# A change to a kernel

A Trainium2 kernel in raw Bass. Each change is traced through the code before it is run; then its result is given, and at the end why.

## The inputs

From the reference program:

~~~python
D_MODEL = 2048
BATCH = 1
SEQ = 256
DEPTH = 1
SSM_WIDTH = D_MODEL // 2
SSM_GROUP = 16
SSM_GROUPS = SSM_WIDTH // SSM_GROUP
SSM_STATE = 64
ATTN_WIDTH = D_MODEL - SSM_WIDTH
HEAD_DIM = 128
N_HEADS = ATTN_WIDTH // HEAD_DIM
DILATED_BRANCHES = ((128, 1), (512, 4), (2048, 16))
FFN_HIDDEN = ((8 * D_MODEL + 3 * 256 - 1) // (3 * 256)) * 256
IN_PROJ_WIDTH = SSM_WIDTH + 3 * ATTN_WIDTH
N_MOD = 6
DT_MIN = 1e-3
DT_MAX = 1e-1
NORM_EPS = 1e-6
MASK_VALUE = -1e30
CHUNK = 64
N_META = 16
D_MIX = D_MODEL
D_POOL = D_MIX // 2
POOL_WINDOWS = (2, 4, 8, 16)
N_POOL_GROUPS = len(POOL_WINDOWS)
POOL_GROUP = D_POOL // N_POOL_GROUPS
D_ATT = D_MIX - D_POOL
N_HEADS_2 = D_ATT // HEAD_DIM
D_IN = D_POOL + 3 * D_ATT + N_HEADS_2
D_FF = ((8 * D_MODEL // 3 + 255) // 256) * 256
Q_BLOCK = 128
EPS = 1e-6
_drawn_inputs = setup_inputs
def setup_inputs(seed=0):
    out = dict(first_inputs(seed))
    for name, value in second_inputs(seed + 1).items():
        if name != "x":
            out[name + "_2"] = value
    return out
def setup_inputs(seed=0):
    import zlib
    import numpy as np
    out = dict(_drawn_inputs(seed))
    spreads = {}
    factors = {'norm1_w': 8.0,
     'ssm_a_re': 64.0,
     'ssm_a_im': 64.0,
     'ssm_log_dt': 64.0,
     'ssm_b_re': 64.0,
     'ssm_b_im': 64.0,
     'ssm_c_re': 64.0,
     'ssm_c_im': 64.0,
     'q_norm_w': 8.0,
     'k_norm_w': 8.0,
     'norm2_w': 8.0,
     'ffn1_norm_2': 11.368,
     'q_norm_2': 128.667,
     'k_norm_2': 101.287,
     'ffn2_norm_2': 10.932,
     'mix_norm_2': 4.001,
     'b_forget_2': 33.024,
     'pool_scale_2': 8.0}
    for name, (base, spread) in spreads.items():
        noise = np.random.default_rng([zlib.crc32(name.encode()), seed]).standard_normal(out[name].shape)
        drawn = base * np.exp(spread * noise) if base else spread * noise
        out[name] = __import__('jax').numpy.asarray(drawn.astype(out[name].dtype))
    for name, factor in factors.items():
        out[name] = (out[name] * factor).astype(out[name].dtype)
    return out
~~~

## The kernel

This version passes the check below. Parts that the changes do not touch are left out, as marked.

~~~python
from contextlib import ExitStack
import numpy as np
import concourse.bass as bass
from concourse import mybir
F32 = mybir.dt.float32
F32R = mybir.dt.float32r
ALU = mybir.AluOpType
ACT = mybir.ActivationFunctionType
AX_X = mybir.AxisListType.X
P = 128
D = 2048
KT = D // P
QUADS = KT // 4
SEQ = 256
META = 16
T = META + SEQ
HALFW = D // 2
HEADS = HALFW // P
FF = 5632
GROUP = 512
CK = 4
RING = 4
PARTS = (4, 4, 3)
# ... lines 24 to 28 left out
EPS = 1e-6
# ... lines 30 to 35 left out
SEQ_COLS = slice(META, T)
V_C, V_N1, V_N2, V_F1, V_MIX, V_F2, V_D, V_PS, V_QK = 0, 16, 32, 48, 64, 80, 96, 104, 112
V_ROWS = 116
SHIFT1, SCALE1, GATE1, SHIFT2, SCALE2, GATE2 = 0, 16, 32, 48, 64, 80
C_IDENT, C_ONES, C_ONEHOT, C_END = 0, 128, 256, 256 + HEADS * HEADS
def constants():
    ident = np.eye(P, dtype=np.float32)
    onehot = np.tile(np.eye(HEADS, dtype=np.float32).reshape(1, -1), (P, 1))
    const = np.concatenate([ident, np.ones((P, P), np.float32), onehot], axis=1)
    steps = np.tile(np.arange(SEQ, dtype=np.float32), (P, 1))
    sel = np.zeros((HEADS, HEADS, P), np.float32)
# ... lines 47 to 52 stand in the diff
        d = q - k
        m = ((d >= 0) & (d <= 128)).astype(np.float32)
# ... lines 55 to 57 left out
        dist.append(np.where(m > 0, d, 1e36).astype(np.float32))
        k2 = np.arange(META + P * (qt + 1))[None]
# ... lines 60 to 66 stand in the diff
        self.name, self.iters, self.groups, self.cpg, self.order = name, iters, groups, cpg, order
        self.body = len(order)
        self.per = {k: order.count(k) for k in "SV"}
        self.n0 = tally["n"]
        self.before = {k: tally[k] for k in "SV"}
# ... lines 72 to 85 left out
    def add(name, iters, groups, cpg, order=None):
        ph.append(Phase(tally, name, iters, groups, cpg, order or "S" * (groups * cpg)))
    def ffn(name):
        for i, groups in enumerate(PARTS):
# ... lines 90 to 104 left out
def build(nc, a, out):
    phases = plan()
    byname = {p.name: p for p in phases}
    order = {p.name: i for i, p in enumerate(phases)}
    stack = ExitStack()
    with stack:
# ... lines 111 to 114 left out
        def at(name, shape, dt=F32, offset=None):
            n = 4 * int(np.prod(shape[1:]))
            if offset is None:
                offset = cursor[0]
                cursor[0] += (n + 63) // 64 * 64
                assert cursor[0] <= base + slab_bytes, (name, cursor[0] - base, slab_bytes)
            return nc.alloc_sbuf_tensor_at(name, shape, dt, offset=offset)
# ... lines 122 to 127 left out
        act_hi = at("act_hi", [P, KT, T], F32R)
        act_lo = at("act_lo", [P, KT, T], F32R)
# ... lines 130 to 136 left out
        proj = at("proj", [P, 32, T])
# ... lines 138 to 142 left out
        vecs = at("vecs", [P, V_ROWS])
        mod = at("mod", [P, 96])
        bada = at("bada", [P, 96])
        gain = at("gain", [P, KT])
# ... lines 147 to 152 stand in the diff
            return const[:, C_ONEHOT + HEADS * h:C_ONEHOT + HEADS * (h + 1)]
        xin = at("xin", [P, 2, D], offset=hid_at)
        metain = at("metain", [META, D], offset=hid_at + 16384)
# ... lines 156 to 165 left out
        def over(which, name, shape, dt=F32):
# ... lines 167 to 204 left out
        sel = over("m", "sel", [HEADS, HEADS, P])
        sel_r = at("sel_r", [HEADS, HEADS, P], F32R, offset=area["m"][0] - 4 * HEADS * P)
        vt_at = area["m"][0]
        vt = over("m", "vt", [P, 3, HEADS, P])
        vt2 = at("vt2", [P, 3, 4, P], offset=vt_at)
        win2 = at("win2", [P, 2, 2, T], offset=vt_at + 4 * 3 * 4 * P)
        lg = over("m", "lg", [P, 2, T])
        ex = over("m", "ex", [P, 2, T])
        pn = over("m", "pn", [P, 2, T])
        pt = over("m", "pt", [P, 2, 3 * P])
        area["m"][0] += 256
        rq = at("rq", [HEADS, 5, T], offset=ssq_at)
        rq2 = at("rq2", [HEADS, 4, T], offset=ssq_at)
        rq2_r = at("rq2_r", [HEADS, 4, T], F32R, offset=ssq_at)
        proj_r = at("proj_r", [P, 32, T], F32R, offset=proj_at)
        head_sq = at("head_sq", [P, 4, T], offset=proj_at)
# ... lines 221 to 227 stand in the diff
        fg_r = at("fg_r", [HEADS, 4, T], F32R, offset=fg_at)
        bf = over("m", "bf", [HEADS, 1])
        cq = over("m", "cq", [P, 2, HEADS])
        sq = at("sq", [P, 2, T])
        ps = stack.enter_context(nc.psum_tensor("ps", [P, 8, 512], F32))
        def sem(name):
            return stack.enter_context(nc.semaphore(name))
# ... lines 235 to 237 left out
        bank_free = [sem("bank_free_a"), sem("bank_free_b")]
# ... lines 239 to 244 left out
        const_in, vec_in, x_in, mix_in = sem("const_in"), sem("vec_in"), sem("x_in"), sem("mix_in")
        x_t, vec_t, vec_copied, cond_ready, mod_ready = sem("x_t"), sem("vec_t"), sem("vec_copied"), sem("cond_ready"), sem("mod_ready")
        res_in, acc_step, mod_sum, mod_read = (sem(n) for n in ("res_in", "acc_step", "mod_sum", "mod_read"))
        par_t, c_turned, c_ready = (sem(n) for n in ("par_t", "c_turned", "c_ready"))
        e_mul, e_pow, e_slot, c_mul, c_pow, c_slot = (sem(n) for n in ("e_mul", "e_pow", "e_slot", "c_mul", "c_pow", "c_slot"))
        bt_ps, bt_ready, k_ps, t_ready, s_ready, y_mm = (sem(n) for n in ("bt_ps", "bt_ready", "k_ps", "t_ready", "s_ready", "y_mm"))
        fr_step, fr_ready, tab_step, tab_ready, dec_ready, dd_ready = (sem(n) for n in (
            "fr_step", "fr_ready", "tab_step", "tab_ready", "dec_ready", "dd_ready"))
# ... lines 253 to 258 stand in the diff
        pre_act, pre_pool, par_ready, inverse = sem("pre_act"), sem("pre_pool"), sem("par_ready"), sem("inverse")
        gelu_done, y_split, pool_zero = sem("gelu_done"), sem("y_split"), sem("pool_zero")
        wf_split, wf_in = sem("wf_split"), sem("wf_in")
        tile_done, tile_free = sem("tile_done"), sem("tile_free")
        heads_squared, heads_summed, heads_read, heads_root, heads_rstd, heads_spread, heads_normed = (sem(n) for n in (
            "heads_squared", "heads_summed", "heads_read", "heads_root", "heads_rstd", "heads_spread", "heads_normed"))
        sel_turned = sem("sel_turned")
        fg_mm, fg_step, cq_t, cq_ready = sem("fg_mm"), sem("fg_step"), sem("cq_t"), sem("cq_ready")
        pooled, pmm, pm_val, pm_hi, pm_free = sem("pooled"), sem("pmm"), sem("pm_val"), sem("pm_hi"), sem("pm_free")
# ... lines 268 to 273 left out
        def source(name):
# ... lines 275 to 279 left out
            if name in ("w_in", "w_out", "w_in_2", "w_out_2"):
                w = rows(a[name][0], 0, D)
                first = GATE1 if name == "w_in" else SCALE2
# ... lines 283 to 287 left out
            h0 = GROUP * sum(PARTS[:part])
# ... lines 289 to 304 left out
        def stream(sp, name, head=True, rest=True):
# ... lines 306 to 354 left out
        def gather(pe, acc, bank_, col):
            for m in range(4):
                mm = pe.matmul(ps[:, bank_, col + m:col + m + 1], acc[:, P * m:P * m + P], ones[:, 0:1], start=True, stop=True,
                               skip_group_check=True)
# ... lines 359 to 411 left out
        def group_index(p, it, g):
            return 1 + p.g0 // 2 + g // 2 + it * (p.groups // 2)
# ... lines 414 to 421 left out
        def products(pe, name, hi, lo, cols, ready, norm=None, beside=None, within=None):
# ... lines 423 to 457 left out
        def link(eng, which, ins):
            s = {"dve": dve_link, "act": act_link, "pool": pool_link}[which]
            linked[which] += 1
            ins.then_inc(s, 1)
            eng.wait_ge(s, linked[which])
# ... lines 463 to 472 left out
        def norm_act(act, name, shift=None):
# ... lines 474 to 476 left out
            if shift is not None:
                n = {"norm1": 0, "norm2": 1}[name]
                for q in range(QUADS):
                    v = (val, sig)[q % 2]
                    act.wait_ge(norm_val, QUADS * i + q + 1)
                    for t in range(4):
                        ins = act.activation(v[:, t, :], v[:, t, :], ACT.Identity,
                                             bias=mod[:, shift + 4 * q + t:shift + 4 * q + t + 1])
# ... lines 485 to 493 left out
        def norm_dve(dve, name, weight, w0, shift, second):
# ... lines 495 to 498 left out
            def scaled(q):
# ... lines 500 to 502 left out
                for t in range(4):
                    k = 4 * q + t
                    ins = dve.scalar_tensor_tensor(out=v[:, t, :], in0=res[:, k, :], scalar=weight[:, w0 + k:w0 + k + 1],
# ... lines 506 to 542 left out
        def next_lo(dve, name, q):
            dve.wait_ge(next_hi_ready, QUADS * list(LATER).index(name) + q + 1)
            for t in range(4):
                k = 4 * q + t
                ins = dve.scalar_tensor_tensor(out=into(name)[1][:, k, :], in0=res[:, k, :], scalar=vecs[:, LATER[name] + k:LATER[name] + k + 1],
# ... lines 548 to 563 left out
        def scaled_out(dve, p, it, g):
            group_done(dve, p, it, g)
            cols = slice(0, T)
            dst = proj[:, 4 * g:4 * g + 4, cols] if isinstance(it, int) and it == 0 else \
# ... lines 568 to 571 left out
        def copy_out(act, p, it, g):
# ... lines 573 to 575 left out
            if it == 0:
                for t in range(4):
                    for j in range(STEP):
                        ins = act.activation(proj[32 * j:32 * j + 32, 4 * g:4 * g + 4, step_cols(t)],
                                             src[32 * t:32 * t + 32, :, j:SEQ:STEP], ACT.Copy)
# ... lines 581 to 586 stand in the diff
        FFNS = ("ffn1", "ffn2", "ffn3")
        def hid0(p):
# ... lines 589 to 636 left out
        def add_dve(scale):
            def evac(dve, p, it, g):
# ... lines 639 to 641 left out
                for m in range(4):
# ... lines 643 to 646 left out
                    ins = dve.scalar_tensor_tensor(out=r, in0=ps[:, 4 * (g % 2) + m, 0:n], scalar=s, in1=r,
# ... lines 648 to 706 left out
        SSM_IN = 16 * 8
        BLOCKS = SSM_TILES // 4
        BASE = 5
# ... lines 710 to 909 left out
        def ssm_act(act, m):
            if m == 3:
                act.wait_ge(pool_zero, 2)
                act.wait_ge(pre_pool, PRE_STEPS)
                e_slots(act, 0)
            i, slot = ssm_turn(m, 1)
            if slot == 0 and i < BLOCKS:
                act.wait_ge(bt_ps, i + 1)
                if i:
                    act.wait_ge(s_ready, i)
                act.activation(bt[:, :, :, :].rearrange("p r t n -> p r (t n)"), ps[:, 5:7, :], ACT.Copy).then_inc(bt_ready, 1)
            if slot == 1:
                if i < BLOCKS:
                    tables(act, i)
                if i:
                    act.wait_ge(k_ps, i)
                    if i >= 2:
                        act.wait_ge(y_mm, i - 1)
                    k_ = ps[0:32, 5, :].rearrange("p (t q) -> p t q", t=4)
                    for j in range(STEP):
                        ins = act.activation(tt[32 * j:32 * j + 32, :, 32 * j:P], k_[:, :, 0:P - 32 * j], ACT.Copy)
                    ins.then_inc(t_ready, 1)
            if slot == 2:
                if i:
                    act.wait_ge(y_mm, i)
                    act.activation(proj[:, i - 1, SEQ_COLS], ps[:, 7, 0:SEQ], ACT.Copy).then_inc(y_ready, 1)
                if i < BLOCKS:
                    c_slots(act, i)
                if i + 1 < BLOCKS:
                    e_slots(act, i + 1)
# ... lines 940 to 969 left out
        def c_powers(dve, i):
# ... lines 971 to 984 left out
            for h in range(2):
                dve.tensor_tensor(c_view(h, 0)[:, :, 1:5, h, :], m0[half_rows(h)], m1[half_rows(h)], ALU.add)
                ins = dve.tensor_tensor(c_view(h, 1)[:, :, 1:5, h, :], m2[half_rows(h)], m3[half_rows(h)], ALU.subtract)
            ins.then_inc(c_pow, 1)
        def ssm_dve(dve, m):
            i, slot = ssm_turn(m, 1)
            if slot == 0 and i:
                states_out(dve, i - 1)
            if slot == 1 and i < BLOCKS:
                states_in(dve, i)
            if slot == 2 and i < BLOCKS:
                c_powers(dve, i)
        def ssm_pe(pe, m):
# ... lines 998 to 1003 stand in the diff
                    pe.wait_ge(t_ready, i - 1)
                for r in range(2):
# ... lines 1006 to 1008 left out
            if slot == 1:
# ... lines 1010 to 1019 left out
                if i:
# ... lines 1021 to 1023 left out
                    for t in range(4):
                        for r in range(2):
                            pe.matmul(ps[0:32, 5, P * t:P * t + P], eb[:, b, r, t, 96:P], cp[:, r, t, 0:P], start=(r == 0), stop=False)
# ... lines 1027 to 1032 stand in the diff
                    g = GATE1_AT.index(m)
                    pe.wait_ge(acc_step, CK * (byname["w_in"].before["V"] + 4 * g + 4))
                    gather(pe, accg1[:, g % 2, :], 7, SEQ + 4 * g)
                if i:
                    pe.wait_ge(t_ready, i)
                    pe.wait_ge(h_ready, i)
                    for t in range(4):
                        o = STEPS * t
                        pe.matmul(ps[:, 7, o:o + STEPS], tt[:, t, :], proj[:, i - 1, step_cols(t)], start=True, stop=False)
# ... lines 1042 to 1047 stand in the diff
            @block.sync
            def _(sp):
                sp.dma_start(vin[V_C:V_C + 16, :], a["c"].rearrange("a (t p) -> (a t) p", p=P)).then_inc(vec_in, 16)
                for row, nm in ((V_N1, "norm1_w"), (V_N2, "norm2_w"), (V_F1, "ffn1_norm_2"), (V_MIX, "mix_norm_2"), (V_F2, "ffn2_norm_2")):
                    sp.dma_start(vin[row:row + 16, :], a[nm].rearrange("a (t p) -> (a t) p", p=P)).then_inc(vec_in, 16)
                sp.dma_start(vin[V_D:V_D + 8, :], a["ssm_d"][0].rearrange("(t g) c -> t (g c)", t=8)).then_inc(vec_in, 16)
                sp.dma_start(vin[V_PS:V_PS + 8, :], a["pool_scale_2"].rearrange("a (t p) -> (a t) p", p=P)).then_inc(vec_in, 16)
# ... lines 1055 to 1062 left out
            def _(act):
# ... lines 1064 to 1101 left out
                for r in range(2):
                    for h in range(2):
                        src = ps[half_rows(h), 2 * r:2 * r + 2, :].rearrange("p b (i q) -> p (b i) q", q=32)[:, :, 16 * h:16 * h + 16]
                        ins = act.activation(ctr[half_rows(h), r, :, :], src, ACT.Copy, scale=(1.0, -1.0)[r])
                ins.then_inc(c_ready, 1)
# ... lines 1107 to 1113 stand in the diff
            def _(pool):
                ssm_pool(pool)
            @block.vector
            def _(dve):
# ... lines 1118 to 1124 left out
                dve.reciprocal(q_(13), q_(13)).then_inc(inverse, 1)
                loop(dve, 2, 5, ada_body)
                mean_dve(dve, "norm1", 4)
                root_dve(dve, "norm1")
# ... lines 1129 to 1136 stand in the diff
                dve.wait_ge(pre_pool, PRE_STEPS)
                dve.tensor_tensor(mod[:, 0:32], ps[:, 5, 0:32], bada[:, 0:32], ALU.add).then_inc(bank_free[1], 1)
                dve.wait_ge(bank_free[1], 1)
                dve.tensor_scalar(gain[:, :], mod[:, 16:32], 1.0, None, ALU.add).then_inc(bank_free[0], 1)
# ... lines 1141 to 1147 stand in the diff
            @block.tensor
            def _(pe):
                pe.wait_ge(const_in, 16)
                pe.wait_ge(vec_in, 16 * 13)
                pe.transpose(ps[:, 7, 0:V_ROWS], vin[:, :], ident[0:V_ROWS, 0:V_ROWS]).then_inc(vec_t, 1)
                pe.transpose(ps[:, 7, P:P + 96], badain[:, :], ident[0:96, 0:96]).then_inc(vec_t, 1)
# ... lines 1154 to 1182 left out
                        params_pe(pe)
                products(pe, "w_in", act_hi, act_lo, SEQ_COLS, counted(act_ready, ACT0["norm1"]), beside=lambda m: ssm_pe(pe, m))
# ... lines 1185 to 1424 stand in the diff
                for j in range(STEP):
                    for t in range(4):
                        ins = pool.tensor_scalar(ynat[32 * t:32 * t + 32, :, META + j:T:STEP], proj[32 * j:32 * j + 32, 0:8, step_cols(t)], 1.0, None, ALU.mult)
# ... lines 1428 to 1445 stand in the diff
        SPREAD_AT = {12 * (1 + n // 8) + n % 8: n for n in range(16)}
        SCORE_AT = {14 + i + 4 * (i // 8): i for i in range(16)}
        TURN_AT = {s_ + 1: i for s_, i in SCORE_AT.items()}
        WEIGH_AT = {s_ + 2: i for s_, i in SCORE_AT.items()}
# ... lines 1450 to 1458 left out
        def mix_unit(i):
            h, qt = UNITS[i]
            keys = slice(0, META + P * (qt + 1))
# ... lines 1462 to 1469 left out
        def mix_pe(pe, m):
# ... lines 1471 to 1485 left out
            if m in SCORE_AT:
                h, qt, u, keys, n = mix_unit(SCORE_AT[m])
# ... lines 1488 to 1494 left out
                pe.matmul(ps[:, 4, 0:n], sel_r[:, h, :], fg_r[:, 1, keys], start=False, stop=True).then_inc(score, 1)
            if m in TURN_AT:
                h, qt, u, keys, n = mix_unit(TURN_AT[m])
                pe.wait_ge(p_norm, u + 1)
                pe.wait_ge(p_copied, u)
                if u % 8 == 0:
                    pe.wait_ge(v_copied, 4 + 3 * (u // 8 - 1))
                for cols, r, k in mix_keys(qt):
                    mm = pe.transpose(ps[0:r, 6, P * k:P * k + P], pn[:, u % 2, cols], ident)
                mm.then_inc(p_t, 1)
            if m in SUM_AT:
                n = SUM_AT[m]
                pe.wait_ge(heads_squared, n + 1)
                pe.wait_ge(heads_read, n)
                if n >= 2:
                    pe.wait_ge(pv_free, 16 + WEIGH_AT[m])
# ... lines 1511 to 1513 left out
            if m in WEIGH_AT:
                h, qt, u, keys, n = mix_unit(WEIGH_AT[m])
# ... lines 1516 to 1518 left out
                tiles = mix_keys(qt)
# ... lines 1520 to 1532 left out
            if m in TURN_V_AT:
                for g in TURN_V_AT[m]:
                    half, kt = divmod(g, 3)
                    if kt == 0:
                        pe.wait_ge(*evicted(5 if half else 2))
                        pe.wait_ge(p_copied, 16 + 8 * half)
                        pe.wait_ge(pv_free, 16 + 8 * half)
                        pe.wait_ge(heads_read, 2 + 2 * half)
                    if kt == 2:
                        pe.wait_ge(v_copied, 4 + g)
                    for h in range(4):
                        x = proj[:, 24 + 4 * half + h, :]
                        if kt < 2:
                            mm = pe.transpose(ps[:, 6 + kt, P * h:P * h + P], x[:, META + P * kt:META + P * kt + P], ident)
                        else:
                            mm = pe.transpose(ps[0:META, 6, P * h:P * h + P], x[:, 0:META], ident)
                    mm.then_inc(v_t, 1)
# ... lines 1550 to 1591 left out
        def out_products(pe):
            p = byname["w_out_2"]
            for n in range(16):
                mix_pe(pe, 32 + n)
                g, c, first, last = out_chunk(n)
# ... lines 1597 to 1616 left out
        def mix_dve(dve, m):
# ... lines 1618 to 1621 left out
            if at_ in WEIGH_AT:
                h, qt, u, keys, n = mix_unit(WEIGH_AT[at_])
# ... lines 1624 to 1633 left out
            if at_ in SCORE_AT:
                h, qt, u, keys, n = mix_unit(SCORE_AT[at_])
                x = lg[:, u % 2, 0:n]
                c0 = 0 if qt == 0 else META + P
# ... lines 1638 to 1966 left out
~~~

## The check

Each version is built for the chip and then run in the instruction-level simulator with its race detector on. The run must end, and the outputs must be finite and agree with the reference within bounds. A version can fail by a data race, a semaphore race, a deadlock, NaN or inf, wrong values, a read of memory that it has not written, or a refusal by the build. The simulator fills memory that was never written with NaN and refuses most reads of bytes that still belong to an earlier tile.

## Change 1, to the kernel above

~~~diff
--- before.py
+++ after.py
@@ -47,6 +47,7 @@
     for h in range(HEADS):
         sel[h, h] = 1.0
     dist, mult, mask = [], [], []
+    slopes = [-(2.0 ** -(h + 1)) for h in range(HEADS)]
     for qt in range(2):
         q = np.arange(P * qt, P * qt + P)[:, None]
         k = np.arange(P * (qt + 1))[None]
@@ -60,7 +61,7 @@
         mask.append(np.where(q + META >= k2, 0.0, -1e30).astype(np.float32))
     return {
         "const": const, "steps": steps, "sel": sel.reshape(HEADS, HEADS * P),
-        "dilated": np.concatenate(dist + mult, axis=1), "causal": np.concatenate(mask, axis=1),
+        "dilated": np.concatenate([np.float32(s) * d for s in slopes for d in dist], axis=1), "mult": np.concatenate(mult, axis=1), "causal": np.concatenate(mask, axis=1),
     }
 class Phase:
     def __init__(self, tally, name, iters, groups, cpg, order):
@@ -147,6 +148,7 @@
         cond = at("cond", [P, KT])
         half_pi = at("half_pi", [P, 1])
         qk_gain = at("qk_gain", [P, 4])
+        hs = at("hs", [P, 5, 32])
         ident = const[:, C_IDENT:C_IDENT + P]
         ones = const[:, C_ONES:C_ONES + P]
         def onehot(h):
@@ -221,7 +223,8 @@
         st = over("m", "st", [P, 2, 4])
         pw_at = area["m"][0]
         pw = over("m", "pw", [P, 4, 2, 256])
-        dil = at("dil", [P, 768], offset=pw_at)
+        dil = at("dil", [P, HEADS, 384], offset=pw_at)
+        mult = at("mult", [P, 384], offset=pw_at + 4 * 384 * HEADS)
         causal = over("m", "causal", [P, 416])
         fg_at = area["m"][0]
         fg = over("m", "fg", [HEADS, 4, T])
@@ -253,6 +256,7 @@
         rot_step, g_ready, h_ready, y_ready, y_nat = (sem(n) for n in ("rot_step", "g_ready", "h_ready", "y_ready", "y_nat"))
         hs_sq, hs_mm, hs_ms, hs_root, hs_rstd, hs_bc, hs_done = (sem(n) for n in (
             "hs_sq", "hs_mm", "hs_ms", "hs_root", "hs_rstd", "hs_bc", "hs_done"))
+        hs_read, kf_t, kf_copied, bias_in = sem("hs_read"), sem("kf_t"), sem("kf_copied"), sem("bias_in")
         v_t, v_copied = sem("v_t"), sem("v_copied")
         score, logit, negmax, expd, wgt, p_norm, p_t, p_copied, pv, pv_hi, pv_free = (sem(n) for n in (
             "score", "logit", "negmax", "expd", "wgt", "p_norm", "p_t", "p_copied", "pv", "pv_hi", "pv_free"))
@@ -581,6 +585,8 @@
                 ins.then_inc(bank_free[g % 2], 1)
                 return
             k = it * 4 * p.groups + 4 * g
+            if k == 24:
+                act.wait_ge(hs_mm, 4)
             if k == 28:
                 act.wait_ge(mod_sum, 16)
             act.activation(proj[:, k:k + 4, cols], src, ACT.Copy).then_inc(bank_free[g % 2], 1)
@@ -998,6 +1004,8 @@
             i, slot = ssm_turn(m, 0)
             if slot == 0 and i < BLOCKS:
                 b = i % 2
+                if m - 1 in HEADS_AT:
+                    pe.wait_ge(hs_read, HEADS_AT.index(m - 1) + 1)
                 pe.wait_ge(e_pow, 2 * i + 2)
                 pe.wait_ge(e_slot, i + 1)
                 if i >= 2:
@@ -1027,6 +1035,8 @@
                         mm = pe.matmul(ps[0:32, 5, P * t:P * t + 32], ident[:, 32 * t:32 * t + 32], dd[:, 32 * t:32 * t + 32], start=False, stop=True)
                     mm.then_inc(k_ps, 1)
             if slot == 2:
+                if m in HEADS_AT:
+                    heads_pe(pe, m)
                 if i >= 2:
                     pe.wait_ge(y_ready, i - 1)
                 if m in GATE1_AT:
@@ -1042,6 +1052,44 @@
                         for r in range(2):
                             mm = pe.matmul(ps[:, 7, o + 1:o + STEPS], cp[:, r, t, 32:160], hh[:, r, t, 0:STEPS - 1], start=False, stop=(r == 1))
                     mm.then_inc(y_mm, 1)
+        HEADS_AT = (19, 22, 25, 28)
+        def squares_at(m):
+            return {17: 0, 20: 1, 23: 2, 26: 3}.get(m)
+        def heads_act(act, m):
+            if m - 1 in HEADS_AT:
+                n = HEADS_AT.index(m - 1)
+                act.wait_ge(hs_mm, n + 1)
+                dst = hs[:, 0, 16 * (n // 2):16 * (n // 2) + 16].rearrange("p (s h) -> p h s", s=2)[:, 4 * (n % 2):4 * (n % 2) + 4, :]
+                act.activation(dst, ps[:, 6, 0:8].rearrange("p (h s) -> p h s", s=2), ACT.Copy).then_inc(hs_read, 1)
+            n = squares_at(m)
+            if n is not None:
+                act.wait_ge(bank_free[n % 2], group_index(byname["w_in"], (n + 2) // 2, n % 2) + 1)
+                if n:
+                    act.wait_ge(hs_mm, n)
+                act.activation(proj[:, 24:28, SEQ_COLS], proj[:, 8 + 4 * n:12 + 4 * n, SEQ_COLS], ACT.Square).then_inc(hs_sq, 1)
+            if m == 30:
+                act.wait_ge(hs_ms, 1)
+                act.activation(hs[:, 2, :], hs[:, 1, :], ACT.Sqrt).then_inc(hs_root, 1)
+        def heads_pe(pe, m):
+            n = HEADS_AT.index(m)
+            pe.wait_ge(hs_sq, n + 1)
+            pe.wait_ge(bt_ready, (m - BASE) // 3 + 1)
+            for e in range(4):
+                for s_ in range(2):
+                    mm = pe.matmul(ps[:, 6, 2 * e + s_:2 * e + s_ + 1], proj[:, 24 + e, META + P * s_:META + P * s_ + P], ones[:, 0:1],
+                                   start=True, stop=True, skip_group_check=True)
+            mm.then_inc(hs_mm, 1)
+        def heads_dve(dve, m):
+            if m == 30:
+                dve.wait_ge(hs_read, 4)
+                dve.tensor_scalar(hs[:, 1, :], hs[:, 0, :], 1.0 / P, EPS, ALU.mult, ALU.add).then_inc(hs_ms, 1)
+            if m == 31:
+                dve.wait_ge(hs_root, 1)
+                link(dve, "dve", dve.reciprocal(hs[:, 2, :], hs[:, 2, :]))
+                link(dve, "dve", dve.tensor_tensor(hs[:, 3, :], hs[:, 2, :], hs[:, 2, :], ALU.mult))
+                link(dve, "dve", dve.tensor_tensor(hs[:, 3, :], hs[:, 3, :], hs[:, 1, :], ALU.mult))
+                link(dve, "dve", dve.tensor_scalar(hs[:, 3, :], hs[:, 3, :], -0.5, 1.5, ALU.mult, ALU.add))
+                dve.tensor_tensor(hs[:, 4, :], hs[:, 2, :], hs[:, 3, :], ALU.mult).then_inc(hs_rstd, 1)
         GATE1_AT = (7, 10, 13, 16, 22, 25, 28)
         block = nc.Block()
         with block:
@@ -1107,7 +1155,7 @@
                 params_turned(act)
                 root_act(act, "norm1")
                 flush = run_phase(act, "w_in", split_hi, bind(act, copy_out), lambda: norm_act(act, "norm1", 0), peel=4,
-                                  beside=lambda m: ssm_act(act, m))
+                                  beside=lambda m: (ssm_act(act, m), heads_act(act, m)))
                 ssm_act(act, 32)
                 flush()
             @block.gpsimd
@@ -1129,8 +1177,8 @@
                 loop(dve, 5, 8, ada_body)
                 dve.wait_ge(vec_copied, 2)
                 scale = float(P) ** -0.5
-                dve.tensor_scalar(qk_gain[:, 0:1], vecs[:, V_QK:V_QK + 1], scale, None, ALU.mult)
-                dve.tensor_copy(qk_gain[:, 1:2], vecs[:, V_QK + 1:V_QK + 2])
+                dve.scalar_tensor_tensor(out=qk_gain[:, 1:2], in0=vecs[:, V_QK:V_QK + 1], scalar=scale, in1=vecs[:, V_QK + 1:V_QK + 2],
+                                         op0=ALU.mult, op1=ALU.mult)
                 dve.tensor_scalar(qk_gain[:, 2:3], vecs[:, V_QK + 2:V_QK + 3], scale, None, ALU.mult)
                 dve.tensor_copy(qk_gain[:, 3:4], vecs[:, V_QK + 3:V_QK + 4])
                 dve.wait_ge(mod_sum, 8)
@@ -1141,7 +1189,7 @@
                 dve.wait_ge(bank_free[0], 1)
                 link(dve, "dve", dve.tensor_tensor(gain[:, :], gain[:, :], vecs[:, V_N1:V_N1 + 16], ALU.mult))
                 run_phase(dve, "w_in", split_lo, nothing, lambda second: norm_dve(dve, "norm1", gain, 0, 0, second), gate1_acc(dve), norm=True,
-                          peel=4, beside=lambda m: ssm_dve(dve, m))
+                          peel=4, beside=lambda m: (ssm_dve(dve, m), heads_dve(dve, m)))
                 ssm_dve(dve, 32)
                 dve.wait_ge(mod_sum, 16)
                 dve.tensor_tensor(mod[:, GATE1:GATE1 + 32], ps[:, 7, SEQ:SEQ + 32], bada[:, GATE1:GATE1 + 32], ALU.add)
@@ -1185,240 +1233,155 @@
                 pe.wait_ge(y_ready, BLOCKS)
                 pe.wait_ge(acc_step, CK * (byname["w_in"].before["V"] + 32))
                 gather(pe, accg1[:, 1, :], 7, SEQ + 28)
-        def head_cols(b):
-            return SEQ_COLS if b == 0 else slice(0, T)
         UNITS = [(h, qt) for h in range(HEADS) for qt in range(2)]
-        def sum_bank(b, w):
-            return ps[0:HEADS, w, 0:T] if b else ps[0:HEADS, 7, SEQ * w:SEQ * w + SEQ]
-        def heads_act(act, b, parts="sr"):
-            cols = head_cols(b)
-            n = cols.stop - cols.start
-            for w in range(2):
-                for h in range(HEADS) if "s" in parts else ():
-                    t = 16 * b + 8 * w + h
-                    if t >= 2:
-                        act.wait_ge(hs_mm, t - 1)
-                    act.activation(sq[:, t % 2, 0:n], proj[:, 8 + 8 * w + h, cols], ACT.Square).then_inc(hs_sq, 1)
-                if "r" in parts:
-                    act.wait_ge(hs_ms, 2 * b + w + 1)
-                    act.activation(rq[:, 1, 0:n], rq[:, 0, 0:n], ACT.Sqrt).then_inc(hs_root, 1)
-        def heads_pe(pe, b):
-            cols = head_cols(b)
-            n = cols.stop - cols.start
-            for w in range(2):
-                for h in range(HEADS):
-                    t = 16 * b + 8 * w + h
-                    pe.wait_ge(hs_sq, t + 1)
-                    pe.matmul(sum_bank(b, w), onehot(h), sq[:, t % 2, 0:n], start=(h == 0), stop=(h == HEADS - 1)).then_inc(hs_mm, 1)
-        def heads_dve(dve, b):
-            cols = head_cols(b)
-            n = cols.stop - cols.start
-            for w in range(2):
-                dve.wait_ge(hs_mm, 16 * b + (8 * w + 8 if b else 16))
-                if w:
-                    dve.wait_ge(hs_root, 2 * b + 1)
-                dve.tensor_scalar(rq[:, 0, 0:n], sum_bank(b, w), 1.0 / P, EPS, ALU.mult, ALU.add).then_inc(hs_ms, 1)
-                dve.wait_ge(hs_root, 2 * b + w + 1)
-                link(dve, "dve", dve.reciprocal(rq[:, 1, 0:n], rq[:, 1, 0:n]))
-                link(dve, "dve", dve.tensor_tensor(rq[:, 2, 0:n], rq[:, 1, 0:n], rq[:, 1, 0:n], ALU.mult))
-                link(dve, "dve", dve.tensor_tensor(rq[:, 2, 0:n], rq[:, 2, 0:n], rq[:, 0, 0:n], ALU.mult))
-                link(dve, "dve", dve.tensor_scalar(rq[:, 2, 0:n], rq[:, 2, 0:n], -0.5, 1.5, ALU.mult, ALU.add))
-                dve.tensor_tensor(rq[:, 3 + w, 0:n], rq[:, 1, 0:n], rq[:, 2, 0:n], ALU.mult).then_inc(hs_rstd, 1)
-                dve.wait_ge(hs_rstd, 2 * b + w + 1)
-        def spread_pe(pe, b, h):
-            n = head_cols(b).stop - head_cols(b).start
-            u = HEADS * b + h
-            if u:
-                pe.wait_ge(hs_done, u)
-            for w in range(2):
-                if h == 0:
-                    pe.wait_ge(hs_rstd, 2 * b + w + 1)
-                mm = pe.matmul(spread_bank(b, w), sel[:, h, :], rq[:, 3 + w, 0:n], start=True, stop=True)
-            mm.then_inc(hs_bc, 1)
-        def spread_bank(b, w):
-            return ps[:, 4 + w, 0:T] if b else ps[:, 4, SEQ * w:SEQ * w + SEQ]
-        def normed_dve(dve, b, h):
-            cols = head_cols(b)
-            dve.wait_ge(hs_bc, HEADS * b + h + 1)
-            for w in range(2):
-                x = proj[:, 8 + 8 * w + h, cols]
-                ins = dve.scalar_tensor_tensor(out=x, in0=x, scalar=qk_gain[:, 2 * b + w:2 * b + w + 1], in1=spread_bank(b, w),
-                                               op0=ALU.mult, op1=ALU.mult)
-            ins.then_inc(hs_done, 1)
-        def span(b, qt):
-            return slice(META if b == 0 else 0, META + P * (qt + 1))
-        VG = [4, 6]
-        def v_groups(b):
-            return [(4 * b + i, i // 2, 4 * (i % 2)) for i in range(VG[b])]
-        def v_pe(pe, b):
-            for g, kt, h0 in v_groups(b):
+        def spread_pe(pe, h):
+            if h:
+                pe.wait_ge(hs_done, h)
+            pe.matmul(ps[:, 4, 0:SEQ], sel[:, h, :], rq[:, 4, 0:SEQ], start=True, stop=True).then_inc(hs_bc, 1)
+        def normed_dve(dve, h):
+            dve.wait_ge(hs_bc, h + 1)
+            x = proj[:, 16 + h, SEQ_COLS]
+            dve.scalar_tensor_tensor(out=x, in0=x, scalar=qk_gain[:, 1:2], in1=ps[:, 4, 0:SEQ], op0=ALU.mult, op1=ALU.mult).then_inc(hs_done, 1)
+        def factors_pe(pe):
+            pe.wait_ge(hs_rstd, 1)
+            for s_ in range(2):
+                mm = pe.transpose(ps[0:HEADS, 5, P * s_:P * s_ + P], hs[:, 4, 16 + 8 * s_:24 + 8 * s_], ident)
+            mm.then_inc(kf_t, 1)
+        def factors_act(act):
+            act.wait_ge(kf_t, 1)
+            act.activation(rq[:, 4, 0:SEQ], ps[0:HEADS, 5, 0:SEQ], ACT.Copy).then_inc(kf_copied, 1)
+        def v_pe(pe, groups):
+            for g in groups:
+                kt, h0 = g // 2, 4 * (g % 2)
                 if g >= 2:
                     pe.wait_ge(v_copied, g - 1)
                 for h in range(h0, h0 + 4):
                     c = 128 * (h - h0)
-                    if kt < 2:
-                        mm = pe.transpose(ps[:, 6 + g % 2, c:c + P], proj[:, 24 + h, META + P * kt:META + P * kt + P], ident)
-                    else:
-                        mm = pe.transpose(ps[0:META, 6 + g % 2, c:c + P], proj[:, 24 + h, 0:META], ident)
+                    mm = pe.transpose(ps[:, 6 + g % 2, c:c + P], proj[:, 24 + h, META + P * kt:META + P * kt + P], ident)
                 mm.then_inc(v_t, 1)
-        def v_act(act, b):
-            for g, kt, h0 in v_groups(b):
+        def v_copy(g):
+            kt, h0 = g // 2, 4 * (g % 2)
+            return vt[:, kt, h0:h0 + 4, :], ps[:, 6 + g % 2, :].rearrange("p (h n) -> p h n", h=4)
+        def v_act(act):
+            for g in (2, 3):
                 act.wait_ge(v_t, g + 1)
-                r = P if kt < 2 else META
-                act.activation(vt[0:r, kt, h0:h0 + 4, :], ps[0:r, 6 + g % 2, :].rearrange("p (h n) -> p h n", h=4),
-                               ACT.Copy).then_inc(v_copied, 1)
-        def key_tiles(b, qt):
-            first = 0 if b == 0 else META
-            tiles = [(slice(first + P * k, first + P * k + P), P, k) for k in range(qt + 1)]
-            return tiles + ([(slice(0, META), META, 2)] if b else [])
-        def units_pe(pe, b, beside):
+                act.activation(*v_copy(g), ACT.Copy).then_inc(v_copied, 1)
+        def v_dve(dve):
+            for g in (0, 1):
+                dve.wait_ge(v_t, g + 1)
+                dve.tensor_copy(*v_copy(g)).then_inc(v_copied, 1)
+        def unit(i):
+            h, qt = UNITS[i]
+            return h, qt, P * (qt + 1), slice(META, META + P * (qt + 1)), slice(META + P * qt, META + P * qt + P)
+        def units_pe(pe):
             def scores(i):
-                h, qt = UNITS[i]
-                u = 16 * b + i
-                keys = span(b, qt)
-                n = keys.stop - keys.start
-                if u >= 2:
-                    pe.wait_ge(logit, u - 1)
-                qs = slice(META + P * qt, META + P * qt + P)
-                mm = pe.matmul(ps[:, u % 2, 0:n], proj[:, 8 + h, qs], proj[:, 16 + h, keys], start=True, stop=(b == 0))
-                if b:
-                    mm = pe.matmul(ps[:, u % 2, 0:n], sel[:, h, :], fg[:, 3, keys], start=False, stop=True)
-                mm.then_inc(score, 1)
+                h, qt, n, keys, qs = unit(i)
+                if i >= 2:
+                    pe.wait_ge(logit, i - 1)
+                pe.matmul(ps[:, i % 2, 0:n], proj[:, 8 + h, qs], proj[:, 16 + h, keys], start=True, stop=True).then_inc(score, 1)
             def turn(i):
-                h, qt = UNITS[i]
-                u = 16 * b + i
-                pe.wait_ge(p_norm, u + 1)
-                if u >= 2:
-                    pe.wait_ge(p_copied, u - 1)
-                for cols, r, k in key_tiles(b, qt):
-                    mm = pe.transpose(ps[0:r, 2 + u % 2, P * k:P * k + P], pn[:, u % 2, cols], ident)
+                h, qt, n, keys, qs = unit(i)
+                pe.wait_ge(p_norm, i + 1)
+                if i >= 2:
+                    pe.wait_ge(p_copied, i - 1)
+                for k in range(qt + 1):
+                    mm = pe.transpose(ps[:, 2 + i % 2, P * k:P * k + P], pn[:, i % 2, P * k:P * k + P], ident)
                 mm.then_inc(p_t, 1)
             def weigh(i):
-                h, qt = UNITS[i]
-                u = 16 * b + i
-                pe.wait_ge(p_copied, u + 1)
-                if u >= 2:
-                    pe.wait_ge(pv_free, u - 1)
-                tiles = key_tiles(b, qt)
-                for n, (cols, r, k) in enumerate(tiles):
-                    mm = pe.matmul(ps[:, 6 + u % 2, 0:P], vt[0:r, k, h, :], pt[0:r, u % 2, P * k:P * k + P],
-                                   start=(n == 0), stop=(n == len(tiles) - 1))
+                h, qt, n, keys, qs = unit(i)
+                pe.wait_ge(p_copied, i + 1)
+                if i >= 2:
+                    pe.wait_ge(pv_free, i - 1)
+                for k in range(qt + 1):
+                    mm = pe.matmul(ps[:, 6 + i % 2, 0:P], vt[:, k, h, :], pt[:, i % 2, P * k:P * k + P], start=(k == 0), stop=(k == qt))
                 mm.then_inc(pv, 1)
-            spread_pe(pe, b, 0)
-            pe.wait_ge(hs_done, HEADS * b + 1)
+            pe.wait_ge(hs_done, 1)
             scores(0)
             for s_ in range(len(UNITS) + 2):
                 if s_ + 1 < len(UNITS):
                     if s_ % 2 == 0 and s_ // 2 + 1 < HEADS:
-                        if b and s_:
-                            pe.wait_ge(pm_val, s_ // 2)
-                        spread_pe(pe, b, s_ // 2 + 1)
+                        spread_pe(pe, s_ // 2 + 1)
                     if s_ % 2:
-                        pe.wait_ge(hs_done, HEADS * b + (s_ + 1) // 2 + 1)
+                        pe.wait_ge(hs_done, (s_ + 1) // 2 + 1)
                     scores(s_ + 1)
                 if s_ == 2:
-                    pe.wait_ge(v_copied, sum(VG[:b + 1]))
+                    pe.wait_ge(v_copied, 4)
                 if s_ >= 2:
                     weigh(s_ - 2)
                 if 1 <= s_ <= len(UNITS):
                     turn(s_ - 1)
-                beside(s_)
-        def units_act(act, b, beside=nothing):
+        def units_act(act, beside=nothing):
             for s_ in range(len(UNITS) + 2):
                 if s_ < len(UNITS):
-                    i = s_
-                    h, qt = UNITS[i]
-                    u = 16 * b + i
-                    n = span(b, qt).stop - span(b, qt).start
-                    act.wait_ge(negmax, u + 1)
-                    if u >= 2:
-                        act.wait_ge(p_norm, u - 1)
-                    if b:
-                        act.activation(ex[:, u % 2, 0:n], lg[:, u % 2, 0:n], ACT.Exp, bias=st[:, u % 2, 1:2],
-                                       accum_out=st[:, u % 2, 2:3]).then_inc(expd, 1)
-                    else:
-                        act.activation(ex[:, u % 2, 0:n], lg[:, u % 2, 0:n], ACT.Exp, bias=st[:, u % 2, 1:2]).then_inc(expd, 1)
+                    h, qt, n, keys, qs = unit(s_)
+                    u = s_ % 2
+                    act.wait_ge(negmax, s_ + 1)
+                    if s_ >= 2:
+                        act.wait_ge(p_norm, s_ - 1)
+                    act.activation(ex[:, u, 0:n], lg[:, u, 0:n], ACT.Exp, bias=st[:, u, 1:2]).then_inc(expd, 1)
                 beside(s_)
                 if s_ >= 2:
-                    i = s_ - 2
-                    h, qt = UNITS[i]
-                    u = 16 * b + i
-                    act.wait_ge(pv, u + 1)
-                    act.activation(act_hi[:, 8 + h, META + P * qt:META + P * qt + P], ps[:, 6 + u % 2, 0:P], ACT.Copy).then_inc(pv_hi, 1)
+                    h, qt, n, keys, qs = unit(s_ - 2)
+                    act.wait_ge(pv, s_ - 1)
+                    act.activation(act_hi[:, 8 + h, qs], ps[:, 6 + s_ % 2, 0:P], ACT.Copy).then_inc(pv_hi, 1)
                 if 1 <= s_ <= len(UNITS):
-                    i = s_ - 1
-                    h, qt = UNITS[i]
-                    u = 16 * b + i
-                    act.wait_ge(p_t, u + 1)
-                    if u >= 2:
-                        act.wait_ge(pv, u - 1)
-                    w = P * (qt + 1)
-                    ins = act.activation(pt[:, u % 2, 0:w], ps[:, 2 + u % 2, 0:w], ACT.Copy)
-                    if b:
-                        ins = act.activation(pt[0:META, u % 2, 2 * P:3 * P], ps[0:META, 2 + u % 2, 2 * P:3 * P], ACT.Copy)
-                    ins.then_inc(p_copied, 1)
-        def units_dve(dve, b, beside=nothing):
-            normed_dve(dve, b, 0)
+                    h, qt, n, keys, qs = unit(s_ - 1)
+                    u = (s_ - 1) % 2
+                    act.wait_ge(p_t, s_)
+                    if s_ >= 3:
+                        act.wait_ge(pv, s_ - 2)
+                    act.activation(pt[:, u, 0:n], ps[:, 2 + u, 0:n], ACT.Copy).then_inc(p_copied, 1)
+        def units_dve(dve, beside=nothing):
+            normed_dve(dve, 0)
             for s_ in range(len(UNITS) + 3):
                 if s_ < len(UNITS):
-                    i = s_
-                    h, qt = UNITS[i]
-                    u = 16 * b + i
-                    n = span(b, qt).stop - span(b, qt).start
-                    x = lg[:, u % 2, 0:n]
-                    dve.wait_ge(score, u + 1)
-                    if b:
-                        c0 = 0 if qt == 0 else META + P
-                        dve.scalar_tensor_tensor(out=x, in0=ps[:, u % 2, 0:n], scalar=cq[:, qt, h:h + 1], in1=causal[:, c0:c0 + n],
-                                                 op0=ALU.add, op1=ALU.add).then_inc(logit, 1)
-                    else:
-                        c0 = 0 if qt == 0 else P
-                        dve.scalar_tensor_tensor(out=x, in0=dil[:, c0:c0 + n], scalar=-(2.0 ** -(h + 1)), in1=ps[:, u % 2, 0:n],
-                                                 op0=ALU.mult, op1=ALU.add).then_inc(logit, 1)
-                    dve.wait_ge(logit, u + 1)
-                    link(dve, "dve", dve.tensor_reduce(st[:, u % 2, 0:1], x, AX_X, ALU.max))
-                    dve.tensor_scalar(st[:, u % 2, 1:2], st[:, u % 2, 0:1], -1.0, None, ALU.mult).then_inc(negmax, 1)
+                    h, qt, n, keys, qs = unit(s_)
+                    u = s_ % 2
+                    x = lg[:, u, 0:n]
+                    dve.wait_ge(score, s_ + 1)
+                    if s_ == 4:
+                        dve.wait_ge(bias_in, 16)
+                    dve.scalar_tensor_tensor(out=x, in0=ps[:, u, 0:n], scalar=hs[:, 4, 8 * qt + h:8 * qt + h + 1], in1=dil[:, h, P * qt:P * qt + n],
+                                             op0=ALU.mult, op1=ALU.add).then_inc(logit, 1)
+                    dve.wait_ge(logit, s_ + 1)
+                    link(dve, "dve", dve.tensor_reduce(st[:, u, 0:1], x, AX_X, ALU.max))
+                    dve.tensor_scalar(st[:, u, 1:2], st[:, u, 0:1], -1.0, None, ALU.mult).then_inc(negmax, 1)
                 beside(s_)
                 if 1 <= s_ <= len(UNITS):
-                    i = s_ - 1
-                    h, qt = UNITS[i]
-                    u = 16 * b + i
-                    n = span(b, qt).stop - span(b, qt).start
-                    dve.wait_ge(expd, u + 1)
-                    if u >= 2:
-                        dve.wait_ge(p_t, u - 1)
-                    e = ex[:, u % 2, 0:n]
-                    if b == 0:
-                        c0 = 3 * P if qt == 0 else 4 * P
-                        link(dve, "dve", dve.scalar_tensor_tensor(out=e, in0=e, scalar=1.0, in1=dil[:, c0:c0 + n], op0=ALU.mult,
-                                                                  op1=ALU.mult, accum_out=st[:, u % 2, 2:3]))
-                    link(dve, "dve", dve.reciprocal(st[:, u % 2, 3:4], st[:, u % 2, 2:3]))
-                    dve.tensor_scalar(pn[:, u % 2, 0:n], e, st[:, u % 2, 3:4], None, ALU.mult).then_inc(p_norm, 1)
+                    h, qt, n, keys, qs = unit(s_ - 1)
+                    u = (s_ - 1) % 2
+                    dve.wait_ge(expd, s_)
+                    if s_ >= 3:
+                        dve.wait_ge(p_t, s_ - 2)
+                    e = ex[:, u, 0:n]
+                    link(dve, "dve", dve.scalar_tensor_tensor(out=e, in0=e, scalar=1.0, in1=mult[:, P * qt:P * qt + n], op0=ALU.mult,
+                                                              op1=ALU.mult, accum_out=st[:, u, 2:3]))
+                    link(dve, "dve", dve.reciprocal(st[:, u, 3:4], st[:, u, 2:3]))
+                    dve.tensor_scalar(pn[:, u, 0:n], e, st[:, u, 3:4], None, ALU.mult).then_inc(p_norm, 1)
                 if s_ % 2 == 0 and s_ // 2 + 1 < HEADS:
-                    normed_dve(dve, b, s_ // 2 + 1)
+                    normed_dve(dve, s_ // 2 + 1)
                 if s_ >= 3:
-                    i = s_ - 3
-                    h, qt = UNITS[i]
-                    u = 16 * b + i
-                    dve.wait_ge(pv_hi, u + 1)
-                    o = slice(META + P * qt, META + P * qt + P)
-                    dve.tensor_tensor(act_lo[:, 8 + h, o], ps[:, 6 + u % 2, 0:P], act_hi[:, 8 + h, o].bitcast(F32),
+                    h, qt, n, keys, qs = unit(s_ - 3)
+                    dve.wait_ge(pv_hi, s_ - 2)
+                    dve.tensor_tensor(act_lo[:, 8 + h, qs], ps[:, 6 + (s_ - 3) % 2, 0:P], act_hi[:, 8 + h, qs].bitcast(F32),
                                       ALU.subtract).then_inc(pv_free, 1)
         block = nc.Block()
         with block:
             @block.sync
             def _(sp):
                 sp.dma_start(sel[:, :, :], a["sel"].rearrange("a (h p) -> a h p", h=HEADS)).then_inc(mix_in, 16)
-                sp.dma_start(dil[:, :], a["dilated"]).then_inc(mix_in, 16)
+                bias = a["dilated"].rearrange("p (h n) -> p h n", h=HEADS)
+                sp.dma_start(dil[:, 0:2, :], bias[:, 0:2, :]).then_inc(mix_in, 16)
+                sp.dma_start(mult[:, :], a["mult"]).then_inc(mix_in, 16)
+                sp.dma_start(dil[:, 2:HEADS, :], bias[:, 2:HEADS, :]).then_inc(bias_in, 16)
             @block.scalar
             def _(act):
-                heads_act(act, 0, "s")
-                heads_act(act, 0, "r")
+                factors_act(act)
                 for h in range(2):
                     act.activation(proj[:, 4 * h:4 * h + 4, SEQ_COLS], proj[:, 4 * h:4 * h + 4, SEQ_COLS],
                                    ACT.Gelu_apprx_tanh).then_inc(gelu_done, 1)
-                v_act(act, 0)
-                units_act(act, 0)
+                v_act(act)
+                units_act(act)
             @block.gpsimd
             def _(pool):
                 pool.wait_ge(gelu_done, 2)
@@ -1428,18 +1391,20 @@
                 ins.then_inc(y_nat, 1)
             @block.vector
             def _(dve):
-                heads_dve(dve, 0)
-                dve.wait_ge(mix_in, SSM_IN + 32)
-                units_dve(dve, 0)
+                v_dve(dve)
+                dve.wait_ge(mix_in, SSM_IN + 48)
+                units_dve(dve)
             @block.tensor
             def _(pe):
-                heads_pe(pe, 0)
-                pe.wait_ge(mix_in, SSM_IN + 32)
-                pe.wait_ge(hs_ms, 2)
-                v_pe(pe, 0)
-                units_pe(pe, 0, nothing)
+                factors_pe(pe)
+                v_pe(pe, (0, 1))
+                pe.wait_ge(mix_in, SSM_IN + 48)
+                pe.wait_ge(kf_copied, 1)
+                spread_pe(pe, 0)
+                v_pe(pe, (2, 3))
+                units_pe(pe)
         y_lo = hid_hi[:, 8:16, :]
-        MIX2 = SSM_IN + 16 * 6
+        MIX2 = SSM_IN + 16 * 7
         MIX_TILES = (8, 16, 24, 12, 20, 28, 4, 0)
         OUT_K = (2, 1, 3, 0)
         SUM_AT = {6: 0, 10: 1, 18: 2, 22: 3}
~~~

### Trace

1. Hunks in order.
- Constants: adds `slopes`, makes "dilated" per head, adds DRAM "mult".
- Buffers: adds `hs` [P,5,32]. `dil` becomes [P,8,384] and `mult` follows it, both placed from `pw_at`.
- Semaphores: `hs_read`, `kf_t`, `kf_copied`, `bias_in`.
- `copy_out`: waits `hs_mm` 4 at k = 24.
- `ssm_pe`: waits `hs_read` in slot 0 and calls `heads_pe` in slot 2 (bank 6).
- New `heads_act/pe/dve`: squares go to `proj[:, 24:28]`, sums to `ps[:, 6, 0:8]`, statistics to `hs`.
- `run_phase` calls gain the head functions; `qk_gain[:, 1:2]` becomes a product and column 0 is dropped.
- Attention block: k alone is normalised through bank 4, factors are turned through bank 5, V copies are split between DVE (groups 0, 1) and ACT (groups 2, 3), and the `b` parameter goes.
- Loads go from two to three on `mix_in` plus one on `bias_in`; `MIX2` goes up by 16.

2. Do the constants match their readers? Per head, "dilated" holds 128 columns for qt 0 and 256 for qt 1, 384 in all. The reader takes `dil[:, h, P*qt:P*qt+n]`: 0:128 for qt 0, 128:384 for qt 1. `mult` has the same layout. The masked entry is at most 1e36 times 0.5, negative and finite. The layout agrees.

3. Space: `dil` is 12288 bytes and `mult` 1536, ending 13824 past `pw_at`. `pw` 8192, `causal` 1664 and `fg` 4352 end at 14208, so the new tiles stay within bytes already reserved, but now also lie on `causal` and part of `fg`. The printed sync code of this block loads neither, and the four other loads counted in `MIX2` are left out. `hs` adds 640 bytes; the slab total is not printed.

4. Head sums, first trip. With BASE = 5, PE m = 19 gives 14, so i = 4, slot 2. `heads_pe` waits `hs_sq` 1, and `bt_ready` (19-5)//3+1 = 5, so ACT has finished reading banks 5 and 6 for block 4. It then writes bank 6 columns 0 to 7. ACT m = 20 waits `hs_mm` 1, reads them and increments `hs_read`. PE m = 20 is slot 0 of block 5 and waits `hs_read` 1 before reusing bank 6. Each start flag clears bits but not data, as the Trainium skill's PSUM page states, so eight single-column results survive.

5. Middle and last trips. PE m = 25: `hs_sq` 3 from ACT m = 23, `bt_ready` 7 from ACT m = 24. ACT m = 26 reads sum 2, then squares n = 3 after `hs_mm` 3, so the scratch is free. PE m = 28 needs `hs_sq` 4 (ACT 26) and `bt_ready` 8 (ACT 27). PE m = 29 has i = 8 and does no slot 0 write if BLOCKS is 8.
Can the k = 24 wait deadlock? Group 6 ends at chunk 27, and `hs_mm` 4 comes at PE m = 28, before that turn's `t_ready` wait. Whether ACT evacuates before splitting chunk 28 depends on `run_phase`, which is left out. Nothing printed closes a cycle.

6. Do the squares read finished tiles? n = 0 reads tiles 8 to 11, from it 1, g 0; n = 3 reads 20 to 23, from it 2, g 1. The waits `group_index(...) + 1` name those releases. Queue placement of the evacuations is left out, though ACT turns 17, 20, 23, 26 follow group ends 11, 15, 19, 23.

7. Statistics: DVE m = 30 waits `hs_read` 4 and increments `hs_ms`; ACT m = 30 takes the root; DVE m = 31 waits `hs_root`, and each dependent DVE step is linked. `hs[:, 4]` ends with q factors at 8*qt+h and k factors at 16+8*s+h. `dst` puts q in 0:16 and k in 16:32, matching both readers. All 32 columns are written.

8. Factors: PE transposes [128, 8] into `ps[0:8, 5, ...]` after `hs_rstd`; ACT copies to `rq[:, 4, 0:SEQ]`; PE waits `kf_copied` 1 before `spread_pe(pe, 0)`. Bank 4 reuse waits `hs_done` h. Scores for head 1 wait `hs_done` 2. The q gain and scale are folded into k's gain, and q's reciprocal root is the per-partition scalar in the logits. The algebra holds.

9. V copies: is `v_copied` still a count of one ordered sequence? PE runs `v_pe(pe, (0, 1))`: g = 0 fills bank 6, g = 1 fills bank 7, without waits. DVE does g 0 and g 1, each `.then_inc(v_copied, 1)`. ACT does g 2 and g 3 with the same increment.
PE at g = 2 executes `pe.wait_ge(v_copied, g - 1)`, which is 1. ACT cannot yet have incremented, because its first copy waits `v_t` 3, so DVE's g 0 copy alone can meet it. PE rewrites bank 6 and raises `v_t` to 3.
At g = 3 PE waits `v_copied` 2, intending DVE's copy of g 1 out of bank 7. But ACT's copy of g 2 now needs only `v_t` 3 and its earlier queue work. Its increment can take the count from 1 to 2.

10. Does anything else order DVE's g 1 copy before that? Between, PE waits `mix_in` and `kf_copied`, neither from DVE. `spread_pe(pe, 0)` skips `hs_done` since h = 0. ACT's `factors_act` and gelu work do not wait on DVE in this block. DVE's g 1 needs only `v_t` 2, but nothing waits for its completion. So the sequence DVE g 0, ACT g 2, then PE's transposes into bank 7 is allowed while DVE still reads bank 7. The wait for 2 has two possible sets of increments, and ACT's increment is unordered with that wait. In likely timing DVE comes first, so values would be right, yet the synchronisation is ambiguous.

11. Remaining places. `pe.wait_ge(v_copied, 4)` needs all four, so it is sound, and later counts still start at 4. Loads: `mix_in` reaches SSM_IN + 48 after the three, and head 2 begins at s_ = 4, where `bias_in` 16 is awaited. The softmax double buffers keep their previous waits: `p_norm`, `p_t`, `pv` and `pv_free` are at the same unit offsets.

12. Weighing: the first phase shows no fault in printed lines, and the values work out. The V copy split puts two engines' increments on one semaphore, and PE's second threshold can be met by the wrong one. The consequence would be a bank 7 overwrite, but the semaphore ambiguity exists on every schedule and is what the detector should report. The forecast is a semaphore race on `v_copied`, with the bank 7 data race as its second form.

Verdict before the run: it fails with a semaphore race (chance of passing: 9 in 100).

### Result

The version failed with a semaphore race.

~~~text
SemaphoreRace: Activation (I-4386) increments semaphore 177:v_copied from 2 to 3 and is not ordered after PE (I-4816)'s wait for it >= 2, which can be met by DVE (I-4537) (incremented it to 2) and also by this update: on hardware the wait may pass after either.
~~~

## Trying a fix

Steps 9 and 10 found it: PE (I-4816) is the `v_copied` wait for 2 at g = 3, DVE (I-4537) the g = 1 copy, Activation (I-4386) the g = 2 copy. ACT's increments must follow both of DVE's; one wait in `v_act` keeps the later counts from 4.

~~~diff
--- before.py
+++ after.py
@@ -1264,4 +1264,5 @@
             return vt[:, kt, h0:h0 + 4, :], ps[:, 6 + g % 2, :].rearrange("p (h n) -> p h n", h=4)
         def v_act(act):
+            act.wait_ge(v_copied, 2)
             for g in (2, 3):
                 act.wait_ge(v_t, g + 1)
~~~

ACT's two increments now come after both DVE increments, the ones PE's wait for 2 counts, so that wait also proves bank 7 read. DVE's copies need only `v_t` 2, which PE raises without a wait on ACT's copies, so no cycle forms; the total stays 4. The remaining risk is a second fault that this race hid, for instance in the left-out loads over the enlarged `dil` area or in later phases. Chance of passing: 84 in 100.

The patched version passed the check.

The patched version passed in the simulator; it was not run on a chip. The added wait puts both ACT increments after both DVE increments, so it cures the fault. It gives up the overlap of ACT's group 2 copy with DVE's group 1 copy, which use different banks. "ACT's increments must follow both of DVE's" is too strong: an increment ordered after PE's wait is safe too, and a separate semaphore for `v_dve` would also serve.

## Why change 1 failed

The rule behind the check's message: an increment that a `>=` wait did not count, but by which that wait can also be met, must be ordered after that wait, or after the increments that it counted. ACT's group 2 increment was ordered after neither.

Before the change `v_act` copied all four groups of this block, so one engine made all these increments in order.

A chip could be harmed (not run): PE could write bank 7 while DVE still reads it, which the Trainium skill's PSUM page gives as a collision with wrong data.

The trace in hindsight. The forecast of the trace was right. Step 9 decided it, by following both engines' increments to the wait for 2; step 10 then showed that no other wait orders DVE's group 1 copy before PE's rewrite of bank 7. The message confirms the semaphore form. The bank 7 overwrite that step 12 names as its second form was not seen in a run; the added wait removes it too. Steps 3, 5 and 6 rested on left-out lines (the slab total and the other loads, `run_phase`, the placement of evacuations). Since the patched version passes with those parts unchanged, those doubts are settled for the simulator.

To carry over. When a change divides work between engines that keep incrementing one semaphore, check for each threshold that is waited for whether another engine's increment can supply the count before the work that the wait is meant for is done.
